# A change to a kernel

A Trainium2 kernel in raw Bass. Each change is traced through the code before it is run; then its result is given, and at the end why.

## The inputs

From the reference program:

~~~python
D_MODEL = 1024
BATCH = 1
SEQ = 256
DEPTH = 2
N_A = DEPTH // 2
N_B = DEPTH - N_A
N_DENSE = (DEPTH + 1) // 2
N_MOE = DEPTH // 2
N_MEM = 256
M_HEADS = 4
M_HEAD_DIM = 64
M_W = M_HEADS * M_HEAD_DIM
A_HEADS = 4
A_QK_DIM = 96
A_V_DIM = 192
A_CHUNK = 64
A_QK_W = A_HEADS * A_QK_DIM
A_V_W = A_HEADS * A_V_DIM
A_IN = 2 * A_QK_W + 2 * A_V_W + 2 * A_HEADS + M_W
MIX_A = A_V_W + M_W
B_HEADS = 6
Q_LORA = 384
KV_LORA = 256
QK_NOPE = 128
QK_ROPE = 64
V_HEAD = 128
B_QK_HEAD = QK_NOPE + QK_ROPE
B_IN = Q_LORA + M_W
MIX_B = B_HEADS * V_HEAD + M_W
ROPE_THETA = 10000.0
Q_BLOCK = 128
D_FF = 3584
N_EXPERTS = 8
TOP_K = 2
EPS = 1e-6
kernel_name = "yoco_mlstm_mla_memory_moe_block"
~~~

The reference program's inputs, by name, type and shape:

~~~text
x: float32 [1, 256, 1024]
mem: float32 [1, 256, 1024]
positions: int32 [1, 256]
a_norm: float32 [1, 1024]
a_w_in: float32 [1, 1024, 2568]
a_gate_bias: float32 [1, 8]
a_head_norm: float32 [1, 768]
a_w_out: float32 [1, 1024, 1024]
b_norm: float32 [1, 1024]
b_w_in: float32 [1, 1024, 640]
b_q_a_norm: float32 [1, 384]
b_w_uq: float32 [1, 384, 1152]
b_q_head_norm: float32 [1, 192]
b_w_out: float32 [1, 1024, 1024]
kv_norm: float32 [1024]
w_dkv: float32 [1024, 320]
kv_a_norm: float32 [256]
w_ukv: float32 [256, 1536]
k_head_norm: float32 [192]
mem_norm: float32 [2, 1024]
mem_w_kv: float32 [2, 1024, 512]
mem_q_norm: float32 [2, 64]
mem_k_norm: float32 [2, 64]
ffn_norm: float32 [2, 1024]
dense_w_gate_up: float32 [1, 1024, 7168]
dense_w_down: float32 [1, 3584, 1024]
moe_router: float32 [1, 1024, 8]
moe_w_gate_up: float32 [1, 8, 1024, 7168]
moe_w_down: float32 [1, 8, 3584, 1024]
~~~

## The kernel

This version passes the check below. Parts that the changes do not touch are left out, as marked.

~~~python
from contextlib import ExitStack
import numpy as np
import concourse.bass as bass
from concourse import mybir
ALU = mybir.AluOpType
ACT = mybir.ActivationFunctionType
AX = mybir.AxisListType
F32 = mybir.dt.float32
FR = mybir.dt.float32r
I32 = mybir.dt.int32
U32 = mybir.dt.uint32
P = 128
EPS = 1e-6
SLOTS = 6
SLOT = 2048
CUTS = 3
CAP = 128
NEG = -float(2.0 ** 100)
ROPE_THETA = 10000.0
def build(nc, T, out):
    SEQ, D = T["x"].shape[1:]
    NT = SEQ // P
    KD = D // P
    NMEM = T["mem"].shape[1]
    AH = T["a_gate_bias"].shape[1] // 2
    AV = T["a_head_norm"].shape[1] // AH
    MH, MD = 4, T["mem_q_norm"].shape[1]
    MW = MH * MD
    AIN = T["a_w_in"].shape[2]
    AQ = (AIN - 2 * AH * AV - 2 * AH - MW) // (2 * AH)
    QL = T["b_q_a_norm"].shape[1]
    KVL = T["kv_a_norm"].shape[0]
    QKH = T["b_q_head_norm"].shape[1]
    BH = T["b_w_uq"].shape[2] // QKH
    ROPE = T["w_dkv"].shape[1] - KVL
    NOPE = QKH - ROPE
    VH = T["w_ukv"].shape[1] // BH - NOPE
    FF = T["dense_w_down"].shape[1]
    NE = T["moe_router"].shape[2]
    HR = ROPE // 2
    assert NT == 2 and KD == 8 and NMEM == SEQ and MW == 256 and AH == 4 and BH == 6 and NOPE == P and VH == P
    PASSES = -(-SEQ // CAP)
    assert CAP <= P
    x_d, mem_d = T["x"][0], T["mem"][0]
    def rows(w):
        return w.rearrange("(k p) n -> p k n", p=P)
    def cols(w, a, b):
        return rows(w)[:, :, a:b]
    aw, bw = T["a_w_in"][0], T["b_w_in"][0]
    aqw, avw = AH * AQ, AH * AV
    o_k, o_v, o_o, o_g = aqw, 2 * aqw, 2 * aqw + avw, 2 * aqw + 2 * avw
    hv = avw // 2
    HD = D // 2
    stream = [
        ("memkv0", cols(T["mem_w_kv"][0], 0, 2 * MW)), ("memkv1", cols(T["mem_w_kv"][1], 0, 2 * MW)),
        ("gmq", cols(aw, o_g, AIN)), ("q", cols(aw, 0, aqw)), ("k", cols(aw, o_k, o_v)),
        ("v0", cols(aw, o_v, o_v + hv)), ("v1", cols(aw, o_v + hv, o_o)),
        ("o0", cols(aw, o_o, o_o + hv)), ("o1", cols(aw, o_o + hv, o_g)),
        ("aout0", cols(T["a_w_out"][0], 0, HD)), ("aout1", cols(T["a_w_out"][0], HD, D)),
    ]
    FB = 2 * P
    NB = FF // FB
    PER = 3 * NB
    KH = KD // 2
    W = 2 * FB
    FFN = [("gu", 0, 0), ("gu", 0, 1)]
    for b in range(1, NB):
        FFN += [("gu", b, 0), ("gu", b, 1), ("dn", b - 1, 0)]
    FFN.append(("dn", NB - 1, 0))
    assert NB % 2 == 0 and PER % SLOTS == 0 and PER % CUTS == 0 and len(FFN) == PER
    EB = 4 * P
    NBE = FF // EB
    PERE = 6 * NBE
    assert PERE == PER and PERE % SLOTS == 0 and PERE % CUTS == 0
    def expert_item(i, b, q):
        return 6 * b + q - (0 if b == 0 and isinstance(i, int) else 2)
    def expert_parts(gu, dn, b, q):
        if q < 4:
            return [(cols(gu, g * FF + b * EB, g * FF + (b + 1) * EB)[:, 2 * q:2 * q + 2, :], slice(0, 2),
                     slice(g * EB, (g + 1) * EB)) for g in range(2)]
        f = 4 * b + 2 * (q - 4)
        return [(rows(dn)[:, f + kk:f + kk + 1, :], slice(kk, kk + 1), slice(0, D)) for kk in range(2)]
    def gu_item(b):
        return max(3 * b - 1, 0)
    def dn_item(b):
        return min(3 * b + 4, PER - 1)
    def ffn_parts(gu, dn, n):
        kind, b, h = FFN[n]
        if kind == "gu":
            return [(cols(gu, g * FF + b * FB, g * FF + (b + 1) * FB)[:, h * KH:(h + 1) * KH, :],
                     KH, slice(0, KH), slice(g * FB, (g + 1) * FB)) for g in range(2)]
        return [(rows(dn)[:, 2 * b + kk:2 * b + kk + 1, :], 2, slice(kk, kk + 1), slice(0, D)) for kk in range(2)]
    FFN0 = len(stream)
    stream += [(f"ffn{n}", None) for n in range(PER)]
    stream += [
        ("dkv", rows(T["w_dkv"])), ("cq", cols(bw, 0, QL)), ("mq", cols(bw, QL, QL + MW)),
        ("ukv", rows(T["w_ukv"])), ("uq", rows(T["b_w_uq"][0])),
        ("bout0", cols(T["b_w_out"][0], 0, HD)), ("bout1", cols(T["b_w_out"][0], HD, D)),
    ]
    NS = len(stream)
    item = {name: n for n, (name, _) in enumerate(stream)}
    place, before_it, filled_at = [], [], []
    at, occupant, fills = -2 * FFN0 % SLOTS, [None] * SLOTS, [0] * SLOTS
    for n, (name, view) in enumerate(stream):
        halves = [at] if view is None else [at, at + 1]
        place.append(at)
        before_it.append(sorted({occupant[h] for h in halves if occupant[h] is not None}))
        fills[at] += 32 if view is None else 16
        filled_at.append(fills[at])
        for h in halves:
            occupant[h] = n
        at = (at + len(halves)) % SLOTS
    E0 = at
    BASE_FILLS = fills
    EXPERT_FILLS = 32 * PERE // SLOTS
    assert place[FFN0] == 0
    with ExitStack() as ctx:
        def sb(name, shape, dt=F32):
            return ctx.enter_context(nc.sbuf_tensor(name, shape, dt))
        sems = {}
        def S(name):
            if name not in sems:
                sems[name] = ctx.enter_context(nc.semaphore(name))
            return sems[name]
        PS = ctx.enter_context(nc.psum_tensor("PS", [P, 8, 512], F32))
        ring = sb("ring", [P, SLOTS * SLOT])
        whi = sb("whi", [P, CUTS, SLOT], FR)
        wlo = sb("wlo", [P, CUTS, SLOT], FR)
        xhi = sb("xhi", [P, KD, SEQ], FR)
        xlo = sb("xlo", [P, KD, SEQ], FR)
        hhi = sb("hhi", [P, 2, SEQ], FR)
        hlo = sb("hlo", [P, 2, SEQ], FR)
        xres = sb("xres", [P, NT, D])
        xn = sb("xn", [P, NT, D])
        xT = sb("xT", [P, KD, SEQ])
        mix = sb("mix", [P, NT, D])
# ... lines 137 to 142 left out
        before = sb("before", [P, P])
        sel = sb("sel", [AH, AH, P])
        NG = 7 * KD + avw // P + QL // P + KVL // P + 4
# ... lines 146 to 165 left out
        def carve(at, *shape):
            n = int(np.prod(shape))
            v = arena[:, at:at + n]
            if len(shape) == 1:
                return v
            names = "abcd"[:len(shape)]
            return v.rearrange(f"p ({' '.join(names)}) -> p {' '.join(names)}",
                               **{c: s for c, s in zip(names, shape)})
# ... lines 174 to 180 left out
        VW = AV + 1
# ... lines 182 to 198 left out
        hn = carve(NT * FB, NT, FB)
        silE, hnE = carve(0, EB)[0:CAP], carve(NT * FB, EB)[0:CAP]
        hhiE, hloE = (h[:, :, :].rearrange("p a s -> p (a s)")[:, 0:4 * CAP].rearrange("p (c s) -> p c s", s=CAP)
                      for h in (hhi, hlo))
# ... lines 203 to 217 left out
        PT = carve(0, BH, 384)
# ... lines 219 to 223 left out
        xe_ = slice(0, CAP)
        yhi, ylo = xhi[0:CAP, :, P:2 * P], xlo[0:CAP, :, P:2 * P]
        NC = (PASSES + 1) * NE
# ... lines 227 to 240 left out
        G = sb("G", [CAP, NT, P], FR)
        NORMS = ["mem", "x0", "mk0", "mk1", "mq0", "hm", "x1", "x2", "ckv", "cq", "mq1", "kh", "qh", "x3"]
        nidx = {n: i for i, n in enumerate(NORMS)}
        def nat(v, W):
            return v.rearrange("p a (h w) -> p a h w", w=W)
# ... lines 246 to 253 left out
        LATE = ("x1", "x2", "x3")
        OWN_SUMS = ("mem", "x0", "x1", "x2", "kh", "qh", "x3")
# ... lines 256 to 259 left out
        def sums(name):
            return sumsq[:, nidx[name] % 2, :]
        def groups(name):
            v = nview[name][0]
            return int(np.prod(v.shape[1:-1]))
        def shaped(tile, name):
            v = nview[name][0]
            t = tile[:, 0:groups(name)]
            if len(v.shape) == 4:
                t = t.rearrange("p (a b) -> p a b", a=v.shape[1])
            return t
        def sq_of(name):
            v = nview[name][0]
            n = int(np.prod(v.shape[1:]))
            at = {"hm": 2048, "mk0": 9728, "mk1": 9728, "mq0": 9728}.get(name, 9472)
            assert at + n <= arena.shape[1]
            base = arena[:, at:at + n]
            if len(v.shape) == 4:
                return base.rearrange("p (a b c) -> p a b c", a=v.shape[1], b=v.shape[2])
            return base.rearrange("p (a b) -> p a b", a=v.shape[1])
        def bcast(ap, n):
            return bass.AP(ap.tensor, ap.offset, [list(d) for d in ap.ap] + [[0, n]])
# ... lines 282 to 289 left out
        TR = [
# ... lines 291 to 300 left out
        UNITS = [(kind, t, g) for kind in ("kv", "q") for t in range(NT) for g in range(BH // 2)]
        UNITS = [(kind, t, g, u % 4) for u, (kind, t, g) in enumerate(UNITS)]
        KQT = [(full[:, 2 * g:2 * g + 2, :], n, 0) for a, b in ((kTn, kTr), (qTn, qTr))
               for full, n in ((a, P), (b, ROPE)) for g in range(BH // 2)]
        KQT = [(dst, n, u % 8) for u, (dst, n, _) in enumerate(KQT)]
        PTB = [6, 7, 0, 1, 2]
        REST = range(2, NB - 2, 2)
        def count(r, per_block, const):
            return const if r is None else r * (2 * per_block) + const
        def upto(i, per_expert, const):
            return const if isinstance(i, int) else i * per_expert + const
        def cut_item(b):
            return [n for n in (3 * b + 1, 3 * b + 2) if n < PER]
        def expert_slot(i, b, q):
            m = expert_item(i, b, q)
            return m, (E0 + m) % SLOTS, m % CUTS
        def k_gain(name, g, k):
            if g is None or (g == "head" and k >= avw // P):
                return None
            return gains[:, gcol[g] + k:gcol[g] + k + 1]
        def through(name):
            return item[name] + 1
        @block.sync
        def _(sp):
            def fill_big(h, view):
                k, n = view.shape[1:]
                sp.dma_start(ring[:, h * SLOT:h * SLOT + k * n].rearrange("p (k n) -> p k n", k=k), view).then_inc(S(f"slot_full{h}"), 16)
            def fill_ffn(h, gu, dn, n):
                for view, k, ks, ns in ffn_parts(gu, dn, n):
                    dst = ring[:, h * SLOT:(h + 1) * SLOT].rearrange("p (k n) -> p k n", k=k)
                    sp.dma_start(dst[:, ks, ns], view).then_inc(S(f"slot_full{h}"), 16)
            for t in range(NT):
                sp.dma_start(memS[:, t], mem_d[t * P:(t + 1) * P]).then_inc(S(f"mem_in{t}"), 16)
            sp.dma_start(xres[:, :, :], x_d.rearrange("(t p) d -> p t d", p=P)).then_inc(S("x_in"), 16)
            for name, v in (("a_norm", T["a_norm"][0]), ("b_norm", T["b_norm"][0]), ("kv_norm", T["kv_norm"]),
                            ("mem0", T["mem_norm"].rearrange("l d -> (l d)")), ("ffn0", T["ffn_norm"].rearrange("l d -> (l d)")),
                            ("head", T["a_head_norm"][0]), ("q_a", T["b_q_a_norm"][0]), ("kv_a", T["kv_a_norm"])):
                k = v.shape[0] // P
                sp.dma_start(grow[gcol[name]:gcol[name] + k, :], v.rearrange("(k p) -> k p", p=P)).then_inc(S("gain_in"), 16)
            for name, v in (("memq0", T["mem_q_norm"]), ("memk0", T["mem_k_norm"])):
                for h in range(2):
                    sp.dma_start(grow[gcol[name]:gcol[name] + 2, h * MD:(h + 1) * MD], v).then_inc(S("gain_in"), 16)
            sp.dma_start(hrow[:, 0:QKH], T["k_head_norm"].rearrange("(a n) -> a n", a=1)).then_inc(S("gain_in"), 16)
            sp.dma_start(hrow[:, QKH:2 * QKH], T["b_q_head_norm"]).then_inc(S("gain_in"), 16)
            fill_big(place[0], stream[0][1])
            gb = T["a_gate_bias"].rearrange("a n -> n a")
            sp.dma_start(bias_i[:, :], gb[0:AH]).then_inc(S("bias_in"), 16)
            sp.dma_start(bias_f[:, :], gb[AH:2 * AH]).then_inc(S("bias_in"), 16)
            for n in (1, 2):
                fill_big(place[n], stream[n][1])
            sp.dma_start(posi[:, :], T["positions"][0].rearrange("(t p) -> p t", p=P),
                         allow_slow_non_contiguous=True).then_inc(S("pos_in"), 16)
            sp.dma_start(router[:, :, :], rows(T["moe_router"][0])).then_inc(S("router_in"), 16)
            for n, (name, view) in enumerate(stream):
                if n < 3:
                    continue
                for m in before_it[n]:
                    if stream[m][1] is None:
                        sp.wait_ge(S("lows"), m - FFN0 + 1)
                    else:
                        sp.wait_ge(S("through"), m + 1)
                if view is None:
                    fill_ffn(place[n], T["dense_w_gate_up"][0], T["dense_w_down"][0], n - FFN0)
                else:
                    fill_big(place[n], view)
            def fill_expert(h, gu, dn, b, q):
                dst = ring[:, h * SLOT:(h + 1) * SLOT].rearrange("p (k n) -> p k n", k=2)
                for view, ks, ns in expert_parts(gu, dn, b, q):
                    sp.dma_start(dst[:, ks, ns], view).then_inc(S(f"slot_full{h}"), 16)
            def load_expert(i, gu, dn, dn_before):
                for b in range(NBE):
                    for q in range(6):
                        if isinstance(i, int) and b == 0 and q >= 4:
                            continue
                        m, h, _ = expert_slot(i, b, q)
                        if isinstance(i, int) and m < SLOTS:
                            sp.wait_ge(S("through"), occupant[h] + 1)
                        else:
                            sp.wait_ge(S("lows"), upto(i, PERE, PER + m - SLOTS + 1))
                        if q < 4:
                            fill_expert(h, gu, dn, b, q)
                        elif b == 0:
                            fill_expert(h, gu, dn_before, NBE - 1, q)
                        else:
                            fill_expert(h, gu, dn, b - 1, q)
                        if isinstance(i, int) and m == SLOTS - 1:
                            sp.dma_start(g1row, T["ffn_norm"][1:2]).then_inc(S("g1_in"), 16)
            def weights_of(e):
                return [w[0][bass.ds(e, 1), :, :].rearrange("e d n -> (e d) n") for w in (T["moe_w_gate_up"], T["moe_w_down"])]
            gu0, dn0 = T["moe_w_gate_up"][0][0], T["moe_w_down"][0][0]
            dn_end = T["moe_w_down"][0][NE - 1]
            load_expert(0, gu0, dn0, None)
            with sp.Fori(1, NE) as e:
                gu, dn = weights_of(e)
                load_expert(e, gu, dn, weights_of(e - 1)[1])
            sp.wait_ge(S("routed"), 1)
            passes = sp.value_load(cnt_i[0:1, 0:1], min_val=1, max_val=PASSES)
            with sp.If(passes > 1):
                with sp.Fori(1, passes) as p:
                    load_expert(p * NE, gu0, dn0, dn_end)
                    with sp.Fori(1, NE) as e:
                        gu, dn = weights_of(e)
                        load_expert(p * NE + e, gu, dn, weights_of(e - 1)[1])
            for q in (4, 5):
                m = q - 6
                h = (E0 + m) % SLOTS
                sp.wait_ge(S("lows"), passes * (NE * PERE) + (PER + m - SLOTS + 1))
                fill_expert(h, None, dn_end, NBE - 1, q)
            for t in range(NT):
                sp.wait_ge(S("x_final"), t + 1)
                sp.dma_start(out[0].rearrange("(t p) d -> p t d", p=P)[:, t], xres[:, t]).then_inc(S("stored"), 16)
            sp.wait_ge(S("stored"), 16 * NT)
        @block.gpsimd
        def _(pool):
# ... lines 415 to 421 left out
            def rstd_of(name):
                e, g = nidx[name], groups(name)
                if e > 1:
                    pool.wait_ge(S("scaled"), e - 1)
                pool.wait_ge(S("sums"), e + 1)
                pool.tensor_scalar(meansq[:, e % 2, 0:g], sums(name)[:, 0:g], EPS, None, ALU.add).then_inc(S("mean_eps"), 1)
                pool.wait_ge(S("mean_eps"), e + 1)
                pool.tensor_tensor(rstd[:, e % 2, 0:g], meansq[:, e % 2, 0:g], nhalf[:, 0:g], ALU.pow).then_inc(S("rstds"), 1)
# ... lines 430 to 460 left out
        def _(act):
            def square(name):
                e, (v, dst, w) = nidx[name], nview[name]
                if e > 1:
                    act.wait_ge(S("rstds"), e - 1)
# ... lines 466 to 480 left out
            def y_high():
                nc.scalar.activation(yhi, PS[0:CAP, 4:6, :].rearrange("p a (k n) -> p (a k) n", n=P), ACT.Copy,
                                     scale=gate[:, 0:1]).then_inc(S("y_high"), 1)
            def x_high(i):
                act.wait_ge(S("gathered"), i + 1)
                nc.scalar.activation(xhi[:, :, xe_], PS[:, 6:8, 0:4 * CAP].rearrange("p a (k n) -> p a k n", n=CAP),
                                     ACT.Copy).then_inc(S("xhi_ready"), 1)
            def hi_of(n, r=None):
                if n >= CUTS or r is not None:
                    act.wait_ge(S("through"), count(r, 3, FFN0 + n - CUTS + 1))
                h = n % SLOTS
                act.wait_ge(S(f"slot_full{h}"), count(r, 16, filled_at[FFN0 + n]))
                nc.scalar.activation(whi[:, n % CUTS, :], ring[:, h * SLOT:(h + 1) * SLOT], ACT.Copy).then_inc(S("highs"), 1)
            def block(b, r=None):
                for n in cut_item(b):
                    if b > 0:
                        hi_of(n, r)
                act.wait_ge(S("through"), count(r, 3, FFN0 + gu_item(b) + 2))
                for t in range(NT):
                    last = nc.scalar.activation(sil[:, t], PS[:, t, 0:FB], ACT.Silu, scale=rx[:, t:t + 1])
                last.then_inc(S("silu"), 1)
                if 3 * b + 3 < PER:
                    hi_of(3 * b + 3, r)
                act.wait_ge(S("h_turned"), count(r, 1, b + 1))
                nc.scalar.activation(hhi[:, :, :], PS[:, 3, :].rearrange("p (a s) -> p a s", a=2), ACT.Copy).then_inc(S("h_high"), 1)
            def dense():
                for b in (0, 1):
                    block(b)
                with act.Fori(0, len(REST)) as r:
                    for b in (2, 3):
                        block(b, r)
                for b in (NB - 2, NB - 1):
                    block(b)
            def expert_hi(i, b, q):
                m, h, j = expert_slot(i, b, q)
                if m >= CUTS or not isinstance(i, int):
                    act.wait_ge(S("through"), upto(i, PERE, NS + m - CUTS + 1))
                act.wait_ge(S(f"slot_full{h}"), upto(i, EXPERT_FILLS, BASE_FILLS[h] + 32 * (m // SLOTS + 1)))
                nc.scalar.activation(whi[:, j, :], ring[:, h * SLOT:(h + 1) * SLOT], ACT.Copy).then_inc(S("highs"), 1)
            def hidden_high(n):
                act.wait_ge(S("h_turned"), n)
                nc.scalar.activation(hhiE, PS[:, 3, 0:4 * CAP].rearrange("p (c s) -> p c s", c=4), ACT.Copy).then_inc(S("h_high"), 1)
            def expert(i):
                first = isinstance(i, int)
                for b in range(NBE):
                    if b == 0 and not first:
                        expert_hi(i, 0, 0)
                        expert_hi(i, 0, 1)
                    if b > 0 or not first:
                        expert_hi(i, b, 2)
                        hidden_high(i * NBE + (NB + b))
                    if b == 1 and not first:
                        y_high()
                    expert_hi(i, b, 3)
                    if b > 0 or not first:
                        expert_hi(i, b, 4)
                        expert_hi(i, b, 5)
                    act.wait_ge(S("through"), upto(i, PERE, NS + expert_item(i, b, 3) + 1))
                    nc.scalar.activation(silE, PS[0:CAP, 0, :], ACT.Silu).then_inc(S("silu"), 1)
                    if b < NBE - 1:
                        expert_hi(i, b + 1, 0)
                        expert_hi(i, b + 1, 1)
                x_high(i + 1)
            def evict(name):
                i, (_, _, bank, dsts) = tidx[name], TR[tidx[name]]
                for b in (0, 2):
                    act.wait_ge(S("transposed"), 4 * i + b + 1)
                    for dst, g in dsts:
                        for k in (2 * b, 2 * b + 1):
                            s = k_gain(name, g, k)
                            last = nc.scalar.activation(dst[:, k, :], PS[:, bank + b, (k % 2) * SEQ:(k % 2 + 1) * SEQ], ACT.Copy,
                                                        scale=1.0 if s is None else s)
                    last.then_inc(S("evicted_even"), 1)
            def mem_softmax(l, bank):
                for t in range(NT):
                    for h in range(MH):
                        if t == 0 and h == 0:
                            act.wait_ge(S("mem_max"), l + 1)
                        c = t * MH + h
                        last = nc.scalar.activation(mP[:, t, h], PS[:, bank + 2 * t + h % 2, (h // 2) * 256:(h // 2 + 1) * 256],
                                                    ACT.Exp, bias=sbias[:, c:c + 1], scale=float(MD) ** -0.5,
                                                    accum_out=ssum[:, c:c + 1])
                last.then_inc(S("mem_exp"), 1)
            def mem_turned(l, tb):
                for b in range(2):
                    act.wait_ge(S("mem_pt"), 4 * l + 2 * b + 1)
                    nc.scalar.activation(mPT[:, b, 0:2].rearrange("p h m q -> p (h m q)"), PS[:, tb + 2 * b, :],
                                         ACT.Copy).then_inc(S("mem_pt_even"), 1)
# ... lines 569 to 596 left out
            last.then_inc(S("qT"), 1)
            for half in range(2):
                act.wait_ge(S("through"), through(f"o{half}"))
                for t in range(NT):
                    last = nc.scalar.activation(og[:, t, half * hv:(half + 1) * hv], PS[:, (6, 0)[half] + t, 0:hv], ACT.Sigmoid)
                last.then_inc(S("og"), 1)
            act.wait_ge(S("gate_m"), 1)
# ... lines 604 to 617 left out
            for k in range(KD):
                if k % 2 == 0:
                    act.wait_ge(S("transposed"), 4 * tidx["x1"] + k // 2 + 1)
                last = nc.scalar.activation(xhi[:, k, :], PS[:, k // 2, (k % 2) * SEQ:(k % 2 + 1) * SEQ], ACT.Copy,
                                            scale=k_gain("x1", "ffn0", k))
                if k % 2 == 1:
# ... lines 624 to 632 left out
            act.wait_ge(S("scaled"), nidx["x2"] + 1)
            for name, dst, src, sem in (("dkv", zS, PS[:, 4:6, 0:KVL + ROPE], "zS"), ("cq", cqS, PS[:, 6:8, 0:QL], "cqS"),
                                        ("mq", mqS1, PS[:, 0, :].rearrange("p (t n) -> p t n", t=NT), "mqS")):
                act.wait_ge(S("through"), through(name))
                for t in range(NT):
                    last = nc.scalar.activation(dst[:, t], src[:, t], ACT.Copy, scale=rx[:, t:t + 1])
                last.then_inc(S(sem), 1)
                act.wait_ge(S(sem), 2 if name == "mq" else 1)
                square({"dkv": "ckv", "cq": "cq", "mq": "mq1"}[name])
            for u, (kind, t, g, bank) in enumerate(UNITS):
# ... lines 643 to 651 left out
                else:
                    dst = qF.rearrange("p (t h) n -> p t h n", t=NT)[:, t, 2 * g:2 * g + 2]
                    nc.scalar.activation(dst, PS[:, bank, 0:2 * QKH].rearrange("p (h n) -> p h n", h=2), ACT.Copy)
                    if u == 6:
                        act.wait_ge(S("rstds"), nidx["qh"] - 1)
# ... lines 657 to 664 left out
                if u == 5:
# ... lines 666 to 668 left out
                    square("kh")
            for u, (dst, rws, bank) in enumerate(KQT):
                if u % 2 == 0:
                    act.wait_ge(S("kq_t"), u + 1)
                    nc.scalar.activation(dst, PS[0:rws, bank, :].rearrange("p (h s) -> p h s", h=2), ACT.Copy).then_inc(S("kq_even"), 1)
            for h in range(BH):
                if h % (BH // 2) == 0:
# ... lines 676 to 683 left out
                    n = min(512, BH * 384 - 512 * u)
                    nc.scalar.activation(PT.rearrange("p a b -> p (a b)")[:, 512 * u:512 * u + n], PS[:, bank, 0:n],
                                         ACT.Copy).then_inc(S("att_pt_even"), 1)
            evict("mix1")
            for q in range(CUTS - 1):
                expert_hi(0, 0, q)
            square("x3")
            evict("x3")
            expert_hi(0, 0, CUTS - 1)
            act.wait_ge(S("top2"), 1)
            nc.scalar.activation(gt2[:, 2:4], gt2[:, 0:2], ACT.Exp).then_inc(S("gate2_exp"), 1)
            act.wait_ge(S("routed"), 1)
            passes = act.value_load(cnt_i[0:1, 0:1], min_val=1, max_val=PASSES)
            x_high(0)
            expert(0)
            with act.Fori(1, passes * NE) as i:
                expert(i)
            for q in (4, 5):
                m = q - 6
                h = (E0 + m) % SLOTS
                act.wait_ge(S("through"), passes * (NE * PERE) + (NS + m - CUTS + 1))
                act.wait_ge(S(f"slot_full{h}"), passes * (NE * EXPERT_FILLS) + BASE_FILLS[h] + 32 * (m // SLOTS + 1))
                nc.scalar.activation(whi[:, m % CUTS, :], ring[:, h * SLOT:(h + 1) * SLOT], ACT.Copy).then_inc(S("highs"), 1)
            hidden_high(passes * (NE * NBE) + NB)
            act.wait_ge(S("through"), passes * (NE * PERE) + NS)
            y_high()
        @block.tensor
        def _(pe):
            mm = nc.tensor.matmul
            def tr(dst, src):
                return nc.tensor.transpose(dst, src, ident[0:src.shape[0], 0:src.shape[0]])
            def slot(name, *shape):
                n = item[name]
                pe.wait_ge(S(f"slot_full{place[n]}"), filled_at[n])
                at = place[n] * SLOT
                return ring[:, at:at + int(np.prod(shape))].rearrange("p (k n) -> p k n", k=shape[0])
            def transposes(name):
                _, src, bank, _ = TR[tidx[name]]
                if name in LATE:
                    sums_ = NT * LATE.index(name)
                    pe.wait_ge(S("x_sum"), sums_ + 1)
                for b in range(4):
                    for k in (2 * b, 2 * b + 1):
                        for t in range(NT):
                            if name in LATE and b == 0 and k == 0 and t == 1:
                                pe.wait_ge(S("x_sum"), sums_ + NT)
                            last = tr(PS[:, bank + b, (k % 2) * SEQ + t * P:(k % 2) * SEQ + (t + 1) * P], src[:, t, k * P:(k + 1) * P])
                    last.then_inc(S("transposed"), 1)
            def evicted(name):
                n = 2 * sum(1 for t in TR[:tidx[name] + 1] if t[3])
                pe.wait_ge(S("evicted_even"), n)
                pe.wait_ge(S("evicted_odd"), n)
            def natural(banks, src, w, n, nk=KD, c0=0):
                for t in range(NT):
                    bank, at = banks[t]
                    for k in range(nk):
                        last = mm(PS[:, bank, at:at + n], lhsT=src[:, k, t * P:(t + 1) * P], rhs=w[:, k, c0:c0 + n],
                                  start=(k == 0), stop=(k == nk - 1))
                return last
            def mem_attention(l, kT_, qT_, q_sem, q_val):
                pe.wait_ge(S(q_sem), q_val)
                pe.wait_ge(S("memkT"), 2)
                for par in range(2):
                    for t in range(NT):
                        for pair in range(2):
                            last = mm(PS[:, 4 + 2 * t + par, pair * 256:(pair + 1) * 256],
                                      lhsT=qT_[par * MD:(par + 1) * MD, pair, t * P:(t + 1) * P],
                                      rhs=kT_[par * MD:(par + 1) * MD, pair, :], start=True, stop=True)
                last.then_inc(S("mem_scores"), 1)
            def mem_turn(l, tb):
                pe.wait_ge(S("mem_exp"), l + 1)
                for t in range(NT):
                    for hh in range(2):
                        for h in (2 * hh, 2 * hh + 1):
                            for m in range(2):
                                last = tr(PS[:, tb + 2 * t + hh, ((h % 2) * 2 + m) * P:((h % 2) * 2 + m + 1) * P], mP[:, t, h, m * P:(m + 1) * P])
                        last.then_inc(S("mem_pt"), 1)
            def mem_attention_out(l, tb):
                pe.wait_ge(S("mem_pt_even"), 2 * (l + 1))
                pe.wait_ge(S("mem_pt_odd"), 2 * (l + 1))
                for t in range(NT):
                    for h in range(MH):
                        for m in range(2):
                            last = mm(PS[:, 4, (t * MH + h) * MD:(t * MH + h + 1) * MD], lhsT=mPT[:, t, h, m, :],
                                      rhs=memv[:, l, m, h * MD:(h + 1) * MD], start=(m == 0), stop=(m == 1))
                last.then_inc(S("mem_out"), 1)
            def project_out(names):
                ws = [slot(name, KD, HD) for name in names]
                for t in range(NT):
                    for hh in range(2):
                        for k in range(KD):
                            last = mm(PS[:, 4 + 2 * t + hh, :], lhsT=xT[:, k, t * P:(t + 1) * P], rhs=ws[hh][:, k, :],
                                      start=(k == 0), stop=(k == KD - 1))
                        if t == NT - 1:
                            last.then_inc(S("through"), 1)
                    if t == 0:
                        last.then_inc(S("projected"), 1)
# ... lines 781 to 868 left out
            def three(out_, xh, xl, wh, wl, first, last):
                mm(out_, lhsT=xh, rhs=wh, start=first, stop=False)
                mm(out_, lhsT=xh, rhs=wl, start=False, stop=False)
                return mm(out_, lhsT=xl, rhs=wh, start=False, stop=last)
            def gate_up(b, r=None):
                for h in range(2):
# ... lines 875 to 877 left out
                    for k in range(KH):
                        if b == 0 and k % 2 == 0:
                            pe.wait_ge(S("x1_low"), max((h * KH + k) // 2 + 1, NT))
                        for t in range(NT):
                            x_ = slice(t * P, (t + 1) * P)
# ... lines 883 to 885 left out
            def down(b, r=None):
                n = dn_item(b)
                pe.wait_ge(S("lows"), count(r, 3, n + 1))
                j = n % CUTS
                pe.wait_ge(S("h_low"), count(r, 1, b + 1))
                for kk in range(2):
                    for t in range(NT):
                        for hh in range(2):
                            c0, x_ = kk * D + hh * HD, slice(t * P, (t + 1) * P)
                            last = three(PS[:, 4 + 2 * t + hh, :], hhi[:, kk, x_], hlo[:, kk, x_], whi[:, j, c0:c0 + HD],
                                         wlo[:, j, c0:c0 + HD], b == 0 and kk == 0, b == NB - 1 and kk == 1)
                last.then_inc(S("through"), 1)
            def turn_hidden(b, r=None):
                pe.wait_ge(S("h_ready"), count(r, 1, b + 1))
                for kk in range(2):
                    for t in range(NT):
                        last = tr(PS[:, 3, kk * SEQ + t * P:kk * SEQ + (t + 1) * P], hn[:, t, kk * P:(kk + 1) * P])
                last.then_inc(S("h_turned"), 1)
# ... lines 904 to 1013 left out
            def gather():
                for k in range(KD):
                    for t in range(NT):
                        last = mm(PS[:, 6 + k // 4, (k % 4) * CAP:(k % 4 + 1) * CAP], lhsT=xn[:, t, k * P:(k + 1) * P],
                                  rhs=Sx[:, t, :], start=(t == 0), stop=(t == NT - 1))
                last.then_inc(S("gathered"), 1)
            def combine(t, bank, ready):
                if t == 0:
                    pe.wait_ge(S("y_low"), ready)
                    pe.wait_ge(S("G_ready"), ready)
                for hh in range(2):
                    for part in (yhi, ylo):
                        last = mm(PS[:, bank + hh, :].rearrange("p (k n) -> p k n", n=P), lhsT=G[:, t, :],
                                  rhs=part[:, hh * KH:(hh + 1) * KH, :], start=part is yhi, stop=part is ylo)
                last.then_inc(S(f"combined{t}"), 1)
            pe.wait_ge(S("g1_in"), 16)
            for hh in range(2):
                last = mm(PS[:, 6 + hh, :], lhsT=ones[0:1, :], rhs=g1row[:, hh * HD:(hh + 1) * HD], start=True, stop=True)
            last.then_inc(S("g1_rows"), 1)
            pe.wait_ge(S("routed"), 1)
            passes = pe.value_load(cnt_i[0:1, 0:1], min_val=1, max_val=PASSES)
            pe.wait_ge(S("dispatch"), 1)
            pe.wait_ge(S("x3_gained"), 1)
            gather()
            def expert_cut(i, b, q, j, parts):
                m = expert_item(i, b, q)
                pe.wait_ge(S("highs"), upto(i, PERE, PER + m + 1))
                for out_, xh, xl, c0, first, end in parts:
                    mm(out_, lhsT=xh, rhs=whi[:, j, c0:c0 + HD], start=first, stop=False)
                    mm(out_, lhsT=xl, rhs=whi[:, j, c0:c0 + HD], start=False, stop=False)
                pe.wait_ge(S("lows"), upto(i, PERE, PER + m + 1))
                for out_, xh, xl, c0, first, end in parts:
                    last = mm(out_, lhsT=xh, rhs=wlo[:, j, c0:c0 + HD], start=False, stop=end)
                last.then_inc(S("through"), 1)
            def expert_gate_up(i, b):
                for q in range(4):
                    _, _, j = expert_slot(i, b, q)
                    expert_cut(i, b, q, j, [
                        (PS[0:CAP, g, :], xhi[:, 2 * q + kk, xe_], xlo[:, 2 * q + kk, xe_], kk * D + g * EB, q == 0 and kk == 0,
                         q == 3 and kk == 1) for kk in range(2) for g in range(2)])
            def expert_down(i, b, f):
                for q in (4, 5):
                    _, _, j = expert_slot(i, b, q)
                    expert_cut(i, b, q, j, [
                        (PS[0:CAP, 4 + hh, :], hhiE[:, 2 * (q - 4) + kk, :], hloE[:, 2 * (q - 4) + kk, :], kk * D + hh * HD,
                         f == 0 and q == 4 and kk == 0, f == NBE - 1 and q == 5 and kk == 1) for kk in range(2) for hh in range(2)])
            def turn_expert(n):
                pe.wait_ge(S("h_ready"), n)
                for c in range(4):
                    last = tr(PS[:, 3, c * CAP:(c + 1) * CAP], hnE[:, c * P:(c + 1) * P])
                last.then_inc(S("h_turned"), 1)
            def turn_gates():
                for t in range(NT):
                    tr(PS[0:CAP, 2, t * P:(t + 1) * P], Sx[:, t, :])
                for t in range(NT):
                    last = mm(PS[0:CAP, 2, SEQ:SEQ + 1], lhsT=Sx[:, t, :], rhs=combe[:, t:t + 1], start=(t == 0), stop=(t == NT - 1))
                last.then_inc(S("G_turned"), 1)
            def expert(i):
                first = isinstance(i, int)
                pe.wait_ge(S("xlo_ready"), i + 1)
                for b in range(NBE):
                    expert_gate_up(i, b)
                    if not first and b == 2:
                        combine(0, 6, i)
                    if not first and b == 3:
                        pe.wait_ge(S("added0"), i)
                        combine(1, 6, i)
# ... lines 1081 to 1087 left out
                    if b > 0:
                        if not first and b == 1:
                            pe.wait_ge(S("y_low"), i)
                        pe.wait_ge(S("h_low"), i * NBE + (NB + b))
                        expert_down(i, b, b - 1)
                    elif not first:
                        pe.wait_ge(S("h_low"), i * NBE + NB)
                        expert_down(i, 0, NBE - 1)
                    turn_expert(i * NBE + (NB + b + 1))
            expert(0)
            with pe.Fori(1, passes * NE) as i:
                expert(i)
            pe.wait_ge(S("h_low"), passes * (NE * NBE) + NB)
            for q in (4, 5):
                m = q - 6
                j, M = m % CUTS, passes * (NE * PERE) + (PER + m + 1)
                pe.wait_ge(S("highs"), M)
                pe.wait_ge(S("lows"), M)
                for kk in range(2):
                    for hh in range(2):
                        c, c0 = 2 * (q - 4) + kk, kk * D + hh * HD
                        last = three(PS[0:CAP, 4 + hh, :], hhiE[:, c, :], hloE[:, c, :], whi[:, j, c0:c0 + HD], wlo[:, j, c0:c0 + HD],
                                     False, c == 3)
                last.then_inc(S("through"), 1)
            pe.wait_ge(S("silu"), passes * (NE * NBE) + NB)
            for t, bank in enumerate((6, 0)):
                combine(t, bank, passes * NE)
        @block.vector
        def _(dve):
            v = nc.vector
            chain = [0]
            def then(ins):
                chain[0] += 1
                ins.then_inc(S("dve_step"), 1)
                dve.wait_ge(S("dve_step"), chain[0])
            def norm(name, gain=None, meanwhile=None):
                e, (src, dst, w), g = nidx[name], nview[name], groups(name)
                dst = src if dst is None else dst
                if name not in OWN_SUMS:
                    dve.wait_ge(S("squares"), squares_no[name])
# ... lines 1128 to 1134 left out
                if gain is not None:
                    for k in range(g):
                        last = v.scalar_tensor_tensor(out=dst[:, k], in0=src[:, k], scalar=rstd[:, e % 2, k:k + 1], in1=gain,
                                                      op0=ALU.mult, op1=ALU.mult)
                elif w == D:
# ... lines 1140 to 1144 left out
            def evict(name):
                i, (_, _, bank, dsts) = tidx[name], TR[tidx[name]]
                for b in (1, 3):
                    dve.wait_ge(S("transposed"), 4 * i + b + 1)
                    for dst, g in dsts:
                        for k in (2 * b, 2 * b + 1):
                            s, src = k_gain(name, g, k), PS[:, bank + b, (k % 2) * SEQ:(k % 2 + 1) * SEQ]
                            if s is None:
                                last = v.tensor_copy(dst[:, k, :], src)
                            else:
                                last = v.tensor_scalar(dst[:, k, :], src, s, None, ALU.mult)
                    last.then_inc(S("evicted_odd"), 1)
            def lo_of(n, r=None):
                dve.wait_ge(S("highs"), count(r, 3, n + 1))
                h = n % SLOTS
                v.tensor_tensor(wlo[:, n % CUTS, :], ring[:, h * SLOT:(h + 1) * SLOT], whi[:, n % CUTS, :].bitcast(F32),
                                ALU.subtract).then_inc(S("lows"), 1)
            def block(b, r=None):
# ... lines 1163 to 1175 left out
            def dense():
                for b in (0, 1):
                    block(b)
                with dve.Fori(0, len(REST)) as r:
                    for b in (2, 3):
                        block(b, r)
                for b in (NB - 2, NB - 1):
                    block(b)
            def expert_lo(i, b, q):
                m, h, j = expert_slot(i, b, q)
                dve.wait_ge(S("highs"), upto(i, PERE, PER + m + 1))
                v.tensor_tensor(wlo[:, j, :], ring[:, h * SLOT:(h + 1) * SLOT], whi[:, j, :].bitcast(F32),
                                ALU.subtract).then_inc(S("lows"), 1)
            def hidden_low(n):
                dve.wait_ge(S("h_high"), n)
                v.tensor_tensor(hloE, PS[:, 3, 0:4 * CAP].rearrange("p (c s) -> p c s", c=4), hhiE.bitcast(F32),
                                ALU.subtract).then_inc(S("h_low"), 1)
            def y_low(n):
                dve.wait_ge(S("y_high"), n)
                v.scalar_tensor_tensor(out=ylo, in0=PS[0:CAP, 4:6, :].rearrange("p a (k n) -> p (a k) n", n=P), scalar=gate[:, 0:1],
                                       in1=yhi.bitcast(F32), op0=ALU.mult, op1=ALU.subtract).then_inc(S("y_low"), 1)
            def next_dispatch(i):
                dve.wait_ge(S("G_turned"), i + 1)
                v.tensor_copy(G[:, :, :], PS[0:CAP, 2, 0:SEQ].rearrange("p (t s) -> p t s", t=NT)).then_inc(S("G_ready"), 1)
                v.tensor_copy(gate, PS[0:CAP, 2, SEQ:SEQ + 1])
                for t in range(NT):
                    last = v.tensor_scalar(Sx[:, t], iota, keys[:, t, bass.ds(i + 1, 1)], None, ALU.is_equal)
                v.tensor_copy(combe, combs[:, :, bass.ds(i + 1, 1)].rearrange("p t a -> p (t a)")).then_inc(S("dispatch"), 1)
            def gathered(i):
                dve.wait_ge(S("xhi_ready"), i + 1)
                v.tensor_tensor(xlo[:, :, xe_], PS[:, 6:8, 0:4 * CAP].rearrange("p a (k n) -> p a k n", n=CAP),
                                xhi[:, :, xe_].bitcast(F32), ALU.subtract).then_inc(S("xlo_ready"), 1)
            def add(n, sem, t, bank):
                dve.wait_ge(S(f"combined{t}"), n)
                xv = xres[:, t].rearrange("p (a b) -> p a b", a=2)
                v.tensor_tensor(xv, PS[:, bank:bank + 2, :], xv, ALU.add).then_inc(S(sem), 1)
            def expert(i):
                first = isinstance(i, int)
                for b in range(NBE):
                    if b == 0 and not first:
                        expert_lo(i, 0, 0)
                        expert_lo(i, 0, 1)
                    if b > 0 or not first:
                        expert_lo(i, b, 2)
                        hidden_low(i * NBE + (NB + b))
                    if b == 1 and not first:
                        y_low(i)
                    expert_lo(i, b, 3)
                    if b > 0 or not first:
                        expert_lo(i, b, 4)
                        expert_lo(i, b, 5)
                    dve.wait_ge(S("silu"), i * NBE + (NB + b + 1))
                    v.tensor_tensor(hnE, PS[0:CAP, 1, :], silE, ALU.mult).then_inc(S("h_ready"), 1)
                    if b in (2, 3) and not first:
                        add(i, f"added{b - 2}", b - 2, 6)
                    if b == 4:
                        next_dispatch(i)
                    if b < NBE - 1:
                        expert_lo(i, b + 1, 0)
                        expert_lo(i, b + 1, 1)
                gathered(i + 1)
            def mem_max(l, bank):
                dve.wait_ge(S("mem_scores"), l + 1)
                for t in range(NT):
                    src = PS[:, bank + 2 * t:bank + 2 * t + 2, :].rearrange("p par (pair m) -> p pair par m", pair=2)
                    last = v.tensor_reduce(smax[:, t * MH:(t + 1) * MH].rearrange("p (a b) -> p a b", a=2), src, AX.X, ALU.max)
                then(last)
                v.tensor_scalar(sbias[:, 0:8], smax[:, 0:8], -float(MD) ** -0.5, None, ALU.mult).then_inc(S("mem_max"), 1)
            def mem_turned(l, tb):
                for b in range(2):
                    dve.wait_ge(S("mem_pt"), 4 * l + 2 * b + 2)
                    v.tensor_copy(mPT[:, b, 2:4].rearrange("p h m q -> p (h m q)"), PS[:, tb + 2 * b + 1, :]).then_inc(S("mem_pt_odd"), 1)
            def mem_out(l):
                dve.wait_ge(S("mem_exp"), l + 1)
                then(v.reciprocal(srec[:, 0:8], ssum[:, 0:8]))
                dve.wait_ge(S("mem_out"), l + 1)
                v.tensor_tensor(nat(mix[:, :, D - MW:D], MD), PS[:, 4, :].rearrange("p (t h n) -> p t h n", t=NT, h=MH),
                                bcast(srec[:, 0:8].rearrange("p (a b) -> p a b", a=NT), MD), ALU.mult).then_inc(S("mixed"), 1)
            def add_out(n, l=None):
                for t in range(NT):
                    if t == 0 and l is not None:
                        dve.wait_ge(S("projected"), l + 1)
                    else:
                        dve.wait_ge(S("through"), n)
                    xv = xres[:, t].rearrange("p (a b) -> p a b", a=2)
                    v.tensor_tensor(xv, PS[:, 4 + 2 * t:6 + 2 * t, :], xv, ALU.add).then_inc(S("x_sum"), 1)
# ... lines 1262 to 1289 left out
            v.memset(v1[:, :, :, AV:VW], 1.0)
            for half in range(2):
                dve.wait_ge(S("through"), through(f"v{half}"))
                for t in range(NT):
                    last = v.tensor_copy(v1[:, t, 2 * half:2 * half + 2, 0:AV],
                                         PS[:, 2 + 2 * half + t, 0:hv].rearrange("p (h n) -> p h n", h=2))
                last.then_inc(S("v_out"), 1)
            for l in range(2):
# ... lines 1298 to 1342 left out
            TWO_PI = 2.0 * np.pi
# ... lines 1344 to 1349 left out
            HALF_TURN = 3.1415925
# ... lines 1351 to 1372 left out
            def per_head(ap, n):
                dims = [list(d) for d in ap.ap]
                return bass.AP(ap.tensor, ap.offset, dims[:-1] + [[0, n]] + dims[-1:])
# ... lines 1376 to 1404 left out
            for u, (dst, n, bank) in enumerate(KQT):
                if u % 2 == 1:
                    dve.wait_ge(S("kq_t"), u + 1)
                    v.tensor_copy(dst, PS[0:n, bank, :].rearrange("p (h s) -> p h s", h=2)).then_inc(S("kq_odd"), 1)
            HB = BH // 2
            by_tile = [x[:, 0:2 * BH].rearrange("p (t h) -> p t h", t=NT) for x in (smax, sbias)]
            for half in range(2):
                hs = slice(half * HB, (half + 1) * HB)
                dve.wait_ge(S("att_scores"), (half + 1) * HB)
                v.tensor_reduce(by_tile[0][:, 0, hs], PS[:, hs, 0:P], AX.X, ALU.max)
                then(v.tensor_reduce(by_tile[0][:, 1, hs], PS[:, hs, P:3 * P], AX.X, ALU.max))
# ... lines 1416 to 1495 left out
            for q in (4, 5):
                m = q - 6
                h, j = (E0 + m) % SLOTS, m % CUTS
                dve.wait_ge(S("highs"), passes * (NE * PERE) + (PER + m + 1))
                v.tensor_tensor(wlo[:, j, :], ring[:, h * SLOT:(h + 1) * SLOT], whi[:, j, :].bitcast(F32),
                                ALU.subtract).then_inc(S("lows"), 1)
# ... lines 1502 to 1505 left out
_NAMES = ["x", "mem", "positions", "a_norm", "a_w_in", "a_gate_bias", "a_head_norm", "a_w_out", "b_norm", "b_w_in",
# ... lines 1507 to 1509 left out
def kernel(**inputs):
# ... lines 1511 to 1514 left out
    for name in _NAMES:
        a = np.ascontiguousarray(inputs[name])
        arrays[f"in_{name}"] = a
        views[name] = nc.dram_tensor(f"in_{name}", a.shape, mybir.dt.from_np(a.dtype), kind="ExternalInput").ap()
    shape = arrays["in_x"].shape
    out = nc.dram_tensor("out_x", shape, F32, kind="ExternalOutput").ap()
# ... lines 1521 to 1524 left out
~~~

## The check

Each version is built for the chip and then run in the instruction-level simulator with its race detector on. The run must end, and the outputs must be finite and agree with the reference within bounds. A version can fail by a data race, a semaphore race, a deadlock, NaN or inf, wrong values, a read of memory that it has not written, or a refusal by the build. The simulator fills memory that was never written with NaN and refuses most reads of bytes that still belong to an earlier tile. The race detector takes semaphore waits and drains, with what follows from them, as order. Queue order serves between TensorE's matmuls and transposes, except in the row-tile case below; on another engine it does not order a compute instruction's write after an earlier compute instruction's read, whatever the distance. It also counts as data races, when nothing orders them, two engines on one PSUM bank and 32-partition quadrant, reads included; two matmuls from different row tiles of one tiling mode into one bank and quadrant; and two Pool instructions in which different Q7 cores both read or both write the same 16 partitions, the cores being counted from each operand's start partition. A wait on an engine's compute instruction covers its earlier compute instructions. Most reads of SBUF or PSUM bytes last written under another tensor's name are refused, padding included.

## Change 1, to the kernel above

~~~diff
--- before.py
+++ after.py
@@ -74,12 +74,12 @@
     assert PERE == PER and PERE % SLOTS == 0 and PERE % CUTS == 0
     def expert_item(i, b, q):
         return 6 * b + q - (0 if b == 0 and isinstance(i, int) else 2)
-    def expert_parts(gu, dn, b, q):
+    def expert_view(gu, dn, b, q):
         if q < 4:
-            return [(cols(gu, g * FF + b * EB, g * FF + (b + 1) * EB)[:, 2 * q:2 * q + 2, :], slice(0, 2),
-                     slice(g * EB, (g + 1) * EB)) for g in range(2)]
+            g, half = q // 2, q % 2
+            return cols(gu, g * FF + b * EB, g * FF + (b + 1) * EB)[:, half * KH:(half + 1) * KH, :]
         f = 4 * b + 2 * (q - 4)
-        return [(rows(dn)[:, f + kk:f + kk + 1, :], slice(kk, kk + 1), slice(0, D)) for kk in range(2)]
+        return rows(dn)[:, f:f + 2, :]
     def gu_item(b):
         return max(3 * b - 1, 0)
     def dn_item(b):
@@ -112,7 +112,7 @@
         at = (at + len(halves)) % SLOTS
     E0 = at
     BASE_FILLS = fills
-    EXPERT_FILLS = 32 * PERE // SLOTS
+    EXPERT_FILLS = 16 * PERE // SLOTS
     assert place[FFN0] == 0
     with ExitStack() as ctx:
         def sb(name, shape, dt=F32):
@@ -364,9 +364,7 @@
                 else:
                     fill_big(place[n], view)
             def fill_expert(h, gu, dn, b, q):
-                dst = ring[:, h * SLOT:(h + 1) * SLOT].rearrange("p (k n) -> p k n", k=2)
-                for view, ks, ns in expert_parts(gu, dn, b, q):
-                    sp.dma_start(dst[:, ks, ns], view).then_inc(S(f"slot_full{h}"), 16)
+                fill_big(h, expert_view(gu, dn, b, q))
             def load_expert(i, gu, dn, dn_before):
                 for b in range(NBE):
                     for q in range(6):
@@ -515,7 +513,7 @@
                 m, h, j = expert_slot(i, b, q)
                 if m >= CUTS or not isinstance(i, int):
                     act.wait_ge(S("through"), upto(i, PERE, NS + m - CUTS + 1))
-                act.wait_ge(S(f"slot_full{h}"), upto(i, EXPERT_FILLS, BASE_FILLS[h] + 32 * (m // SLOTS + 1)))
+                act.wait_ge(S(f"slot_full{h}"), upto(i, EXPERT_FILLS, BASE_FILLS[h] + 16 * (m // SLOTS + 1)))
                 nc.scalar.activation(whi[:, j, :], ring[:, h * SLOT:(h + 1) * SLOT], ACT.Copy).then_inc(S("highs"), 1)
             def hidden_high(n):
                 act.wait_ge(S("h_turned"), n)
@@ -535,11 +533,12 @@
                     if b > 0 or not first:
                         expert_hi(i, b, 4)
                         expert_hi(i, b, 5)
-                    act.wait_ge(S("through"), upto(i, PERE, NS + expert_item(i, b, 3) + 1))
+                    act.wait_ge(S("through"), upto(i, PERE, NS + expert_item(i, b, 1) + 1))
                     nc.scalar.activation(silE, PS[0:CAP, 0, :], ACT.Silu).then_inc(S("silu"), 1)
                     if b < NBE - 1:
                         expert_hi(i, b + 1, 0)
                         expert_hi(i, b + 1, 1)
+                act.wait_ge(S("through"), upto(i, PERE, NS + expert_item(i, NBE - 1, 3) + 1))
                 x_high(i + 1)
             def evict(name):
                 i, (_, _, bank, dsts) = tidx[name], TR[tidx[name]]
@@ -702,7 +701,7 @@
                 m = q - 6
                 h = (E0 + m) % SLOTS
                 act.wait_ge(S("through"), passes * (NE * PERE) + (NS + m - CUTS + 1))
-                act.wait_ge(S(f"slot_full{h}"), passes * (NE * EXPERT_FILLS) + BASE_FILLS[h] + 32 * (m // SLOTS + 1))
+                act.wait_ge(S(f"slot_full{h}"), passes * (NE * EXPERT_FILLS) + BASE_FILLS[h] + 16 * (m // SLOTS + 1))
                 nc.scalar.activation(whi[:, m % CUTS, :], ring[:, h * SLOT:(h + 1) * SLOT], ACT.Copy).then_inc(S("highs"), 1)
             hidden_high(passes * (NE * NBE) + NB)
             act.wait_ge(S("through"), passes * (NE * PERE) + NS)
@@ -1049,8 +1048,8 @@
                 for q in range(4):
                     _, _, j = expert_slot(i, b, q)
                     expert_cut(i, b, q, j, [
-                        (PS[0:CAP, g, :], xhi[:, 2 * q + kk, xe_], xlo[:, 2 * q + kk, xe_], kk * D + g * EB, q == 0 and kk == 0,
-                         q == 3 and kk == 1) for kk in range(2) for g in range(2)])
+                        (PS[0:CAP, q // 2, :], xhi[:, (q % 2) * KH + kk, xe_], xlo[:, (q % 2) * KH + kk, xe_], kk * EB,
+                         q % 2 == 0 and kk == 0, q % 2 == 1 and kk == KH - 1) for kk in range(KH)])
             def expert_down(i, b, f):
                 for q in (4, 5):
                     _, _, j = expert_slot(i, b, q)
@@ -1225,6 +1224,7 @@
                         expert_lo(i, b, 4)
                         expert_lo(i, b, 5)
                     dve.wait_ge(S("silu"), i * NBE + (NB + b + 1))
+                    dve.wait_ge(S("through"), upto(i, PERE, NS + expert_item(i, b, 3) + 1))
                     v.tensor_tensor(hnE, PS[0:CAP, 1, :], silE, ALU.mult).then_inc(S("h_ready"), 1)
                     if b in (2, 3) and not first:
                         add(i, f"added{b - 2}", b - 2, 6)
~~~

### Trace

1. The hunks in order.
   - a) `expert_parts` becomes `expert_view`. One view per item replaces two: for q<4 a [128,4,512] block of gate (q=0,1) or up (q=2,3); for q=4,5 a [128,2,1024] block of down.
   - b) `EXPERT_FILLS` goes from 32 to 16 per item; semaphores slot_full{h}.
   - c) `fill_expert` calls `fill_big`; it writes `ring`.
   - d) `expert_hi` waits for 16 per fill.
   - e) ACT: Silu waits for `through` of item q=1 instead of q=3. A new wait on q=3 of the last block precedes `x_high(i + 1)`. Bank 0, `silE`, `xhi`.
   - f) The ACT tail uses the 16-step count.
   - g) PE `expert_gate_up`: items 0,1 write bank 0 and items 2,3 write bank 1, with 4 k-chunks each.
   - h) DVE: a `through` wait is added before `hnE`, which reads bank 1.

2. Shapes of (a) and (c). KD=8, KH=4, FF=3584, EB=512, NBE=7, PERE=42, CAP=128. `cols(...)[:, half*KH:(half+1)*KH, :]` is [128,4,512], or 2048 elements. `fill_big` writes `ring[:, h*SLOT:h*SLOT + k*n]`, again 2048, which is exactly one slot. Down: `rows(dn)[:, f:f+2, :]` is [128,2,1024], or 2048. For b=6, q=5, f=26 and the rows are 26..27 of 28. For g=1, b=6 the columns run to 3584+3584=7168, the end of `gu`. The slot is fully written, so ACT's whole-slot read meets no gap. Both sides have 128 partitions, the last dimension is contiguous and there is no cast, so the SP queue may issue it. `KH` is assigned in `build` before any call.

3. Is the weight layout the one PE reads? Item q holds k-chunk half*4+kk at kk*512. PE takes `whi[:, j, c0:c0 + HD]` with c0=`kk * EB`, HD=512: ranges 0..511 up to 1536..2047. The x operand is `xhi[:, (q % 2) * KH + kk, xe_]`: q=0 takes chunks 0..3, q=1 takes 4..7, q=2 takes 0..3, q=3 takes 4..7. These match. Bank `q // 2` gives gate in 0 and up in 1, as Silu reads `PS[0:CAP, 0, :]` and DVE reads `PS[0:CAP, 1, :]`. Down items keep c0=`kk*D + hh*HD` and the [2,1024] layout, which is unchanged.

4. Accumulation flags. Bank 0 gets start at q=0, kk=0 on the first xh·whi matmul only. The xl and wlo products have start=False. Stop falls on the wlo matmul of q=1, kk=3, the last one issued there. Bank 1 does the same with q=2 and q=3. The Trainium skill's PSUM page says `first_mm` clears bits over the bank and written quadrants. Each bank carries one group, so no other open group is cleared. Per item there are 4 parts × 3 products, each 512 columns wide, one bank. The three-product sum still covers all 8 chunks for both halves.

5. Fill counts. For i=0, items run m=0..39; slot E0+0 gets m=0,6,...,36. Item m=0 waits BASE+16, and one DMA gives 16. Item m=6 waits BASE+32. For i=1, item(0,0) is m=-2, slot (E0+4)%6, with m//6=-1: the wait is 112+BASE+0. Actual fills of that slot: m=4,10,...,34 are six, 96, plus this one, 112. Equal. For i=1, m=0: 112+BASE+16; slot E0 had seven fills (112), and this is the eighth. Equal. The tail at m=-2, m=-1: `passes*(NE*112)+BASE`, the same form. Equal.

6. Could two fills in flight share a slot semaphore? Refills wait for `lows` at PER+m-SLOTS+1, so the DVE subtraction of the slot's previous item is complete. That item waited on `highs`, and ACT had waited for its full fill. For m<SLOTS in expert 0, SP waits for `through` of the occupant. At most one DMA per slot semaphore is pending, and the full 16 means landed data.

7. Does Silu read bank 0 too early? PE increments `through` once per item, in order. For i=0, b=0 the target is NS+2, after item 1 and its stop matmul. For i=0, b=1: item(1,1)=5, target NS+6. For i=3, b=6: 126+NS+36. Each is the item that closes bank 0. PE may meanwhile write bank 1, a different bank, so no PSUM collision.

8. Is bank 0 overwritten under Silu? PE's next bank-0 write is `expert_gate_up(i, b+1)`, after `turn_expert`, whose `h_ready` wait follows DVE's `silu` wait and the bank-1 read. The same chain protects bank 1. In the tail, the combine into banks 0 and 1 comes after the last `turn_expert` and the printed `silu` wait.

9. `silE`: can Silu of b+1 overwrite it while DVE still reads block b? Silu of b+1 needs item(b+1,1), issued by PE after `turn_expert` of b waited on `h_ready` of b. The read has finished.

10. DVE reads bank 1 only after `through` at NS+item(b,3)+1, for i=0, b=0 NS+4. Item 3 carries the stop of bank 1. `silu` alone would no longer imply it, and the added line supplies it. `hnE` overwrites the previous block's input; PE's earlier transposes precede item(b,3), so they are covered.

11. Did the old, later Silu wait cover other ACT writes? `expert_hi(i,b+1,0)` waits for the item three earlier itself, item(b,3) for b≥1 or i≥1. In expert 0, m=4 waits NS+2 and m=5 waits NS+3, exactly the previous users of the same whi cut; m=6 waits NS+4. `hidden_high` writes `hhiE` after `expert_hi(i,b,2)`, which waited for item(b-1,5), its last reader. `y_high` follows the same wait at b=1, so banks 4,5 are complete, and the next down there waits for `y_low`. The write of `yhi` comes after the former expert's combines, which PE issued before later `through` increments. wlo cuts follow through `highs`.

12. `x_high(i+1)` overwrites `xhi[:, :, xe_]`, which PE reads up to item(6,3). The place of `gather()` within the loop is left out. The new wait at `expert_item(i, NBE - 1, 3) + 1`, for i=0 NS+38, closes that read whatever the place. DVE writes `xlo` after `xhi_ready` and its own wait on item(6,3). At the start of an expert PE waits for `xlo_ready`, which covers all eight chunks, so q=0 may read chunks 2 and 3 early.

13. Do the new waits close a cycle? DVE waits for item(b,3) after issuing lo for items 2..5 of block b. PE's item 3 needs highs and lows of item 3, both earlier in ACT and DVE order. ACT's hi for q=5 needs `through` of q=2, and PE's q=2 needs lows of q=2, before DVE's lo of q=3. At b=2 and 3 PE's combines follow gate_up; combine(1) waits for `added0`, produced after DVE's b=2 multiply and independent of the new line. In ACT's final wait, item(6,3) needs hi of (6,3), already issued. SP still waits on unchanged `lows` counts. No cycle appears.

14. `through` has PE as sole writer and is monotone, so a new waiting engine adds no ambiguity. The left-out lines of PE's `expert` (1081–1087) use banks and semaphores the diff does not alter.

15. Weighing: no fault was found. The riskiest new access is DVE's read of bank 1, now that Silu runs after q=1; `dve.wait_ge(S("through"), upto(i, PERE, NS + expert_item(i, b, 3) + 1))` closes it. Next is the `xhi` overwrite, closed by ACT's new wait. The counts of 16 agree at the loop ends. The forecast is a pass.

Verdict before the run: it passes the check (chance of passing: 93 in 100).

### Result

The version passed the check. It also gave the right result on a Trainium2 chip.

## Why change 1 passed

A near version failed with a data race:

~~~text
RaceCondition: Single-core race (core 0)
WRITE(xhi) without proper synchronization with prior op READ(xhi) which is PE instruction #2314, but this WRITE is only synchronized with PE instructions through #2305.
Prior Instruction I-4120 :  PE Matmult wait:S[lows]>=80 out=[dt.float32@PS_set+512:[[4096, 128], [1, 512]]] in=[dt.float32r@wlo_set+2048:[[6144, 128], [1, 512]], dt.float32r@xhi_set+1024:[[2048, 128], [1, 128]]] start_tensor_calc=False stop_tensor_calc=False tile_size=(128, 128) tile_position=(0, 0) 
[cut]
~~~

From that version to this one:

~~~diff
--- before.py
+++ after.py
@@ -539,4 +539,5 @@
                         expert_hi(i, b + 1, 0)
                         expert_hi(i, b + 1, 1)
+                act.wait_ge(S("through"), upto(i, PERE, NS + expert_item(i, NBE - 1, 3) + 1))
                 x_high(i + 1)
             def evict(name):
~~~

The weak place is ACT's `x_high(i + 1)`, which rewrites `xhi` for the next expert. Change 1 lets Silu wait only for `expert_item(i, b, 1)`, since gate now finishes in bank 0 after q=1. PE still reads `xhi` for up at q=2 and q=3. Silu's former wait on item(b,3) had kept `x_high` behind all those reads; the added `expert_item(i, NBE - 1, 3) + 1` wait now does.

The near version lacks only that line, and its message fits. `PS_set+512` is bank 1, `xhi_set+1024` is chunk 4, and `wlo_set+2048` is cut 1. `S[lows]>=80` is 42+37+1, and item(6,3) of expert 0 is 36+3-2=37. So the read is the first wlo matmul of q=3, likely instruction 9 of that item after eight whi matmuls. That puts #2305 at the end of q=2, which ACT had already covered through `expert_hi(0, 6, 5)`: it waits for NS+37, item 36. The writer is likely `x_high(1)`; the message does not name its instruction. Its `gathered` wait evidently did not cover q=3, though where the loop calls `gather()` is left out.

The deciding rule comes from the check: a write on another engine needs semaphore order after the earlier read.

The trace in hindsight. The forecast was right. Step 12 decided it: it named the `xhi` overwrite and the line that closes it, without relying on the omitted place of `gather()`. Three side statements are false. Step 13: "after issuing lo for items 2..5 of block b"; in expert 0, block 0, the loop issues only q=3 before that wait. Step 11: "which waited for item(b-1,5), its last reader"; in expert 0 at b=1, item 6 waits for item 3, which is (0,3), as no (0,5) exists there. Step 13 also calls `added0` "independent of the new line"; DVE's add at b=2 comes after the new `through` wait of that block, which closes no cycle because PE has already issued item(b,3) of block 2 by then. None of the three changes the outcome. The pass settles the doubt about a wait cycle and the fill counts for the runs made. Step 15 ranked the bank 1 read first; the near run shows only the second-ranked hazard, and dropping the bank 1 wait is not run.

To carry over. When a wait is moved to an earlier item because one accumulator finishes sooner, list the later writes on that engine that leaned on the old wait, such as the overwrite of an operand still read by the second accumulator.
